# A change to a kernel

A Trainium2 kernel in Tile. Each change is traced through the code before it is run; then its result is given, and at the end why.

## The inputs

From the reference program:

~~~python
D_MODEL = 1024
BATCH = 1
SEQ = 1024
DEPTH = 2
MLA_HEADS = 8
QK_NOPE_DIM = 128
QK_ROPE_DIM = 64
V_HEAD_DIM = 128
Q_LORA_RANK = 384
KV_LORA_RANK = 256
ROPE_THETA = 10000.0
Q_BLOCK = 128
FOURIER_GROUPS = 4
FOURIER_GROUP_DIM = 128
FOURIER_WIDTH = FOURIER_GROUPS * FOURIER_GROUP_DIM
EVEN_IN_WIDTH = Q_LORA_RANK + KV_LORA_RANK + QK_ROPE_DIM + FOURIER_WIDTH
EVEN_MIX_WIDTH = MLA_HEADS * V_HEAD_DIM + FOURIER_WIDTH
SGU_CHUNK = 128
SGU_GROUPS = 8
SGU_WIDTH = 2 * D_MODEL
SGU_GROUP_DIM = SGU_WIDTH // SGU_GROUPS
D_FF = ((8 * D_MODEL + 3 * 256 - 1) // (3 * 256)) * 256
N_EVEN = (DEPTH + 1) // 2
N_ODD = DEPTH // 2
DN_ALPHA = (2 * DEPTH) ** 0.25
DN_BETA = (8 * DEPTH) ** -0.25
LN_EPS = 1e-5
RMS_EPS = 1e-6
kernel_name = "hybrid_mla_fnet_sgu_deepnorm_encoder"
_drawn_inputs = setup_inputs
def setup_inputs(seed: int = 0) -> dict:
    key = jax.random.key(seed)
    ks = jax.random.split(key, 24)
    def nrm(k, shape, scale):
        return jax.random.normal(k, shape, jnp.float32) * scale
    def gain(k, shape):
        return 1.0 + 0.02 * jax.random.normal(k, shape, jnp.float32)
    def small(k, shape):
        return 0.02 * jax.random.normal(k, shape, jnp.float32)
    E, O, L = N_EVEN, N_ODD, DEPTH
    return {
        "x": jax.random.normal(ks[0], (BATCH, SEQ, D_MODEL), jnp.float32),
        "even_w_in": nrm(ks[1], (E, D_MODEL, EVEN_IN_WIDTH), D_MODEL ** -0.5),
        "even_q_norm": gain(ks[2], (E, Q_LORA_RANK)),
        "even_w_uq": nrm(ks[3], (E, Q_LORA_RANK, MLA_HEADS * (QK_NOPE_DIM + QK_ROPE_DIM)), Q_LORA_RANK ** -0.5),
        "even_kv_norm": gain(ks[4], (E, KV_LORA_RANK)),
        "even_w_uk": nrm(ks[5], (E, KV_LORA_RANK, MLA_HEADS * QK_NOPE_DIM), KV_LORA_RANK ** -0.5),
        "even_w_uv": nrm(ks[6], (E, KV_LORA_RANK, MLA_HEADS * V_HEAD_DIM), KV_LORA_RANK ** -0.5 * DN_BETA),
        "even_w_out": nrm(ks[7], (E, EVEN_MIX_WIDTH, D_MODEL), EVEN_MIX_WIDTH ** -0.5 * DN_BETA),
        "odd_w_in": nrm(ks[8], (O, D_MODEL, 2 * SGU_WIDTH), D_MODEL ** -0.5),
        "odd_sgu_norm_g": gain(ks[9], (O, SGU_WIDTH)),
        "odd_sgu_norm_b": small(ks[10], (O, SGU_WIDTH)),
        "odd_w_spatial": nrm(ks[11], (O, SGU_GROUPS, SGU_CHUNK, SGU_CHUNK), SGU_CHUNK ** -0.5),
        "odd_b_spatial": gain(ks[12], (O, SGU_GROUPS, SGU_CHUNK)),
        "odd_w_out": nrm(ks[13], (O, SGU_WIDTH, D_MODEL), SGU_WIDTH ** -0.5 * DN_BETA),
        "mix_ln_g": gain(ks[14], (L, D_MODEL)),
        "mix_ln_b": small(ks[15], (L, D_MODEL)),
        "ffn_w_gate": nrm(ks[16], (L, D_MODEL, D_FF), D_MODEL ** -0.5),
        "ffn_w_up": nrm(ks[17], (L, D_MODEL, D_FF), D_MODEL ** -0.5 * DN_BETA),
        "ffn_w_down": nrm(ks[18], (L, D_FF, D_MODEL), D_FF ** -0.5 * DN_BETA),
        "ffn_ln_g": gain(ks[19], (L, D_MODEL)),
        "ffn_ln_b": small(ks[20], (L, D_MODEL)),
    }
def setup_inputs(seed=0):
    import zlib
    import numpy as np
    out = dict(_drawn_inputs(seed))
    spreads = {}
    factors = {'even_q_norm': 8.0,
     'even_w_uq': 5.425,
     'even_kv_norm': 8.0,
     'even_w_uk': 5.743,
     'even_w_uv': 4.923,
     'odd_sgu_norm_g': 8.0,
     'odd_sgu_norm_b': 8.0,
     'odd_b_spatial': 8.0}
    for name, (base, spread) in spreads.items():
        noise = np.random.default_rng([zlib.crc32(name.encode()), seed]).standard_normal(out[name].shape)
        drawn = base * np.exp(spread * noise) if base else spread * noise
        out[name] = __import__('jax').numpy.asarray(drawn.astype(out[name].dtype))
    for name, factor in factors.items():
        out[name] = (out[name] * factor).astype(out[name].dtype)
    return out
~~~

## The kernel

This version passes the check below. Parts that the changes do not touch are left out, as marked.

~~~python
import math
from contextlib import ExitStack
import numpy as np
import concourse.bass as bass
import concourse.tile as tile
from concourse import mybir
from concourse.masks import make_identity
F32 = mybir.dt.float32
F32R = mybir.dt.float32r
AF = mybir.ActivationFunctionType
ALU = mybir.AluOpType
AX = mybir.AxisListType
P = 128
D = 1024
S = 1024
NT = S // P
HEADS = 8
QL = 384
KVL = 256
NOPE = 128
ROPE = 64
FG = 4
FD = 128
DFF = 2816
SGU = 2048
ALPHA = 4.0 ** 0.25
LN_EPS = 1e-5
RMS_EPS = 1e-6
QUICK = 6
LAG = 3
SCALE = (NOPE + ROPE) ** -0.5
# ... lines 32 to 60 left out
    def cols(w, width=P, kn=8):
        k, n = w.shape
        w = w.reshape(k // (kn * P), kn, P, n // width, width).transpose(3, 0, 2, 1, 4)
        return c(w.reshape(-1, P, kn * width))
# ... lines 65 to 99 left out
class Trunk:
    def __init__(self, tc, aps, out, dump=None, upto=99):
        self.tc, self.nc, self.a, self.out = tc, tc.nc, aps, out
        self.dump, self.upto = dump or {}, upto
        self.uid = 0
    def name(self, s):
        self.uid += 1
        return f"{s}{self.uid}"
    def pool(self, name, side, bufs=1):
        return self.tc.tile_pool(name=self.name(name), bufs=bufs, side=side, reuse_waits="tile")
    def sub(self, out, a, b):
        self.nc.vector.tensor_tensor(out, a, b, op=ALU.subtract)
    def split(self, hi, lo, src, eng=None):
        self.nc.scalar.copy(hi, src)
        (eng or self.nc.vector).tensor_tensor(lo, src, hi.bitcast(F32), op=ALU.subtract)
    def mm3(self, ps, l, r, start, stop):
        (lh, ll), (rh, rl) = l, r
        mm = self.nc.tensor.matmul
        mm(ps, lh, rh, start=start, stop=False)
        mm(ps, lh, rl, start=False, stop=False)
        mm(ps, ll, rh, start=False, stop=stop)
    def mm_bank(self, shape=(P, 512)):
        return self.ps.tile(list(shape), F32, tag="mm", name=self.name("mm"), bufs=4)
    def s_bank(self, shape=(P, 2, 512)):
        return self.ps.tile(list(shape), F32, tag="S", name=self.name("S"), bufs=2)
    def raw(self, src):
        nraw, _, width = self.wbufs
        r = self.wp.tile([P, width], F32, tag="raw", name=self.name("raw"), bufs=nraw)
        r = r[:, :src.shape[1]]
        self.last_x = self.nc.sync.dma_start(r, src).ins
        return r
    def unit(self, src, kn=None, eng=None):
        r = self.raw(src)
        n = src.shape[1]
        hi, lo = (t[:, :n] for t in self.wpair())
        self.split(hi, lo, r, eng)
        if kn is None:
            return hi, lo
        return tuple(t.rearrange("p (k c) -> p k c", k=kn) for t in (hi, lo))
    def open_weights(self, es, raw, split, width=1024):
        self.wp = es.enter_context(self.pool("wts", "left"))
        self.wbufs = raw, split, width
        self.wcycle, self.wcount = [(self.wp, split)], 0
    def more_weights(self, es, side, n):
        b = (self.wp, self.wbufs[1])
        x = (es.enter_context(self.pool("wtx", side)), n)
        self.wcycle, self.wcount = ([b, b, x] if n == 2 else [b, b, b, b, x]), 0
    def less_weights(self):
        self.wcycle, self.wcount = self.wcycle[:1], 0
    def wpair(self):
        pool, bufs = self.wcycle[self.wcount % len(self.wcycle)]
        self.wcount += 1
        return tuple(pool.tile([P, 1024], F32R, tag=t, name=self.name(t), bufs=bufs) for t in ("whi", "wlo"))
    def to_xT(self, src, t, xT, small=False):
        nc = self.nc
        hi, lo = xT[t // 4]
        c = slice((t % 4) * P, (t % 4 + 1) * P)
        n = 4 if small else 8
        for k0 in range(0, 8, n):
            ps = self.mm_bank((P, 4, P)) if small else self.s_bank((P, 8, P))
            for k in range(n):
                nc.tensor.transpose(ps[:, k, :], src[:, (k0 + k) * P:(k0 + k + 1) * P], self.ident)
            self.split(hi[:, k0:k0 + n, c], lo[:, k0:k0 + n, c], ps)
    def xT_tiles(self, pool):
        return [tuple(pool.tile([P, 8, 512], F32R, tag=f"x{h}{b}", name=self.name("xT")) for h in "hl") for b in range(2)]
    def projT(self, ps, u, xT, tb, off=0, kn=8, width=P):
        hi, lo = u
        xh, xl = xT[tb]
        for k in range(kn):
            c = slice(off, off + width)
            self.mm3(ps, (hi[:, k, c], lo[:, k, c]), (xh[:, k, :], xl[:, k, :]), k == 0, k == kn - 1)
    def dstep(self, pages, units, first, end=None):
        nc = self.nc
        n = len(pages)
        for t in range(NT):
            for c in range(2):
                ps = self.mm_bank()
                tc_, cc = slice(t * P, (t + 1) * P), slice(c * 512, (c + 1) * 512)
                for i, ((ph, pl), (wh, wl)) in enumerate(zip(pages, units)):
                    self.mm3(ps, (ph[:, tc_], pl[:, tc_]), (wh[:, cc], wl[:, cc]), i == 0, i == n - 1)
                if first:
                    nc.vector.scalar_tensor_tensor(self.acc[t][:, cc], self.acc[t][:, cc], ALPHA, ps, ALU.mult, ALU.add)
                else:
                    nc.vector.tensor_tensor(self.acc[t][:, cc], self.acc[t][:, cc], ps, op=ALU.add)
            if end is None:
                continue
            gb, xT, store, ahead = end
            self.ln_tile(self.acc[t], gb, t, xT is None)
            if store is not None:
                store(t)
            if t == 3 and ahead is not None:
                self.ahead = ahead()
            if xT is not None and t >= LAG:
                self.to_xT(self.acc[t - LAG], t - LAG, xT)
        if end is not None and end[1] is not None:
            self.pending = [lambda t=t: self.to_xT(self.acc[t], t, end[1], True) for t in range(NT - LAG, NT)]
    def pend(self):
        if self.pending:
            self.pending.pop(0)()
    def load_gb(self, pool, layer, i):
        g, b = self.a["ln_g"][layer, i], self.a["ln_b"][layer, i]
        gt = pool.tile([P, D], F32, tag="g", name=self.name("g"))
        bt = pool.tile([P, D], F32, tag="b", name=self.name("b"))
        self.nc.sync.dma_start(gt, g.partition_broadcast(P))
        self.nc.sync.dma_start(bt, b.partition_broadcast(P))
        return gt, bt
    def rstd_of(self, out, var, eps, mul=None):
        nc = self.nc
        n = out.shape[1]
        if mul is None:
            nc.vector.tensor_scalar(out, var, eps, None, op0=ALU.add)
        else:
            nc.vector.tensor_scalar(out, var, mul, eps, op0=ALU.mult, op1=ALU.add)
        nc.gpsimd.tensor_tensor(out, out, self.mhalf[:, :n], op=ALU.pow)
    def ln_tile(self, x, gb, t, final):
        nc = self.nc
        st = self.small.tile([P, 2, 6], F32, tag="st", name=self.name("st"))
        mv = self.small.tile([P, 2], F32, tag="mv", name=self.name("mv"))
        rs = self.small.tile([P, 1], F32, tag="rs", name=self.name("rs"))
# ... lines 219 to 222 left out
        if final or t >= QUICK:
            n = 512 if final and t == NT - 1 else D
            for c in range(0, D, n):
                c = slice(c, c + n)
                nc.vector.scalar_tensor_tensor(x[:, c], x[:, c], mv[:, 0:1], gb[0][:, c], ALU.subtract, ALU.mult)
                nc.vector.scalar_tensor_tensor(x[:, c], x[:, c], rs, gb[1][:, c], ALU.mult, ALU.add)
                if final:
                    nc.sync.dma_start(self.out[0, t * P:(t + 1) * P, c], x[:, c])
            return
        nm = self.small.tile([P, 1], F32, tag="lm", name=self.name("lm"))
        nc.vector.tensor_scalar(nm, mv[:, 0:1], rs, -1.0, op0=ALU.mult, op1=ALU.mult)
        nc.scalar.activation(x, x, AF.Identity, bias=nm, scale=rs)
        nc.vector.tensor_tensor(x, x, gb[0], op=ALU.mult)
        nc.gpsimd.tensor_tensor(x, x, gb[1], op=ALU.add)
    def run(self):
        tc, nc, a = self.tc, self.nc, self.a
        with ExitStack() as top:
            self.ps = top.enter_context(tc.tile_pool(name="psum", bufs=2, space=bass.MemoryType.PSUM))
            dr = top.enter_context(tc.tile_pool(name="dram", bufs=1, space=bass.MemoryType.DRAM))
            cp = top.enter_context(self.pool("const", "left"))
            self.small = top.enter_context(self.pool("small", "left", bufs=4))
            self.ident = cp.tile([P, P], F32, name="ident")
            make_identity(nc, self.ident)
            self.ones = cp.tile([P, P], F32, name="ones")
            nc.vector.memset(self.ones, 1.0)
            nc.scalar.copy(self.small.tile([P, 1], F32, tag="nm", name="warm"), self.ones[:, 0:1])
            self.mhalf = cp.tile([P, 8], F32, name="mhalf")
            nc.vector.memset(self.mhalf, -0.5)
            mix = [dr.tile([P, S], F32, name=f"mix{i}") for i in range(12)]
            xs = [dr.tile([P, D], F32, name=f"xs{i}") for i in range(NT)]
            self.pending, self.ahead = [], None
            self.even_front(mix)
            if self.upto <= 1:
                return
            self.open_weights(top, 3, 4)
            self.open_weights(top, 3, 4)
            with ExitStack() as e1:
                xp = e1.enter_context(self.pool("xT1", "right"))
                late = ExitStack()
                with ExitStack() as e2:
                    self.more_weights(e2, "left", 2)
                    self.mlp_pools(e2, "left", late, "right")
                    xT = self.out_proj(mix, xp)
                    xT2 = self.xT_tiles(xp)
                    store = lambda t: nc.gpsimd.dma_start(xs[t], self.acc[t])
                    self.ffn(0, xT, xT2, store, lambda: [self.unit(a["o_v"][i], 4, nc.gpsimd) for i in range(2)])
                self.less_weights()
                vt = self.pool("vt", "left")
                tpages = self.odd_front(xT2, vt.__enter__(), late)
            with ExitStack() as e2:
                self.more_weights(e2, "right", 1)
                self.mlp_pools(e2, "right", e2, "right")
                for t in range(NT):
                    nc.gpsimd.dma_start(self.acc[t], xs[t])
                self.odd_out(tpages, vt)
                self.ffn(1, self.xT3, None, None, None)
                self.xp3.__exit__(None, None, None)
    def dump_tiles(self, name, tiles):
        if name in self.dump:
            for i, t in enumerate(tiles):
                self.nc.sync.dma_start(self.dump[name][i * P:(i + 1) * P, :], t)
    def mlp_pools(self, es, side, late, late_side):
        self.hp = es.enter_context(self.pool("h", side, bufs=4))
        ap = es.enter_context(self.pool("acc", side))
        lp = late.enter_context(self.pool("acl", late_side))
        self.acc = [(ap if t < NT - LAG else lp).tile([P, D], F32, name=self.name("acc")) for t in range(NT)]
        self.gbp = es.enter_context(self.pool("gb", side))
        self.tp = es.enter_context(self.pool("mt", side, bufs=2))
    def hpair(self):
        return tuple(self.hp.tile([P, S], F32R, tag=t, name=self.name(t)) for t in ("hhi", "hlo"))
    def even_front(self, mix):
        nc, a = self.nc, self.a
        col = lambda i: self.unit(a["w_in"][i], 8)
        with ExitStack() as keep:
            self.open_weights(keep, 3, 3)
            cn = keep.enter_context(self.pool("cn", "left"))
            rc = cn.tile([P, S], F32, name="rope_c")
            rs = cn.tile([P, S], F32, name="rope_s")
            pair = lambda n: (cn.tile([P, S], F32R, name=n + "h"), cn.tile([P, S], F32R, name=n + "l"))
            cq = [pair(f"cq{i}") for i in range(3)]
            ckv = [pair(f"ckv{i}") for i in range(2)]
            kr = pair("kr")
            gq = cn.tile([P, 3], F32, name="gq")
            gkv = cn.tile([P, 2], F32, name="gkv")
            with ExitStack() as fs:
                fp = fs.enter_context(self.pool("fefo", "left"))
                fe = [fp.tile([P, 512], F32, name=f"fe{i}") for i in range(FG)]
                fo = [fp.tile([P, 512], F32, name=f"fo{i}") for i in range(FG)]
                f512 = fp.tile([P, FG], F32, name="f512")
                chan = fp.tile([P, 2, 66], F32, name="chan")
                with ExitStack() as es:
                    xp = es.enter_context(self.pool("xT0", "right"))
                    xT = self.xT_tiles(xp)
                    rp = es.enter_context(self.pool("craw", "right"))
                    craw = lambda: rp.tile([P, S], F32, tag="craw", name=self.name("craw"), bufs=3)
                    def load_x(tb, kc):
                        r = self.raw(a["xT"][tb, kc]) if tb else craw()
                        if tb == 0:
                            nc.sync.dma_start(r, a["xT"][tb, kc])
                        r = r.rearrange("p (k c) -> p k c", k=2)
                        hi, lo = xT[tb]
                        k = slice(kc * 2, kc * 2 + 2)
                        self.split(hi[:, k, :], lo[:, k, :], r)
                    first = [self.wpair()]
                    r0 = self.wp.tile([P, 1024], F32, tag="raw", name=self.name("raw"), bufs=3)
                    r1 = self.wp.tile([P, 1024], F32, tag="raw", name=self.name("raw"), bufs=3)
                    for h in range(2):
                        c = slice(h * 512, h * 512 + 512)
                        nc.sync.dma_start(r0[:, c], a["w_in"][0][:, c])
                        nc.sync.dma_start(r1[:, c], a["xT"][0, 0][:, c])
# ... lines 333 to 335 left out
                    load_x(0, 1)
                    first.append(col(1))
                    load_x(0, 2)
                    load_x(0, 3)
                    first.append(col(2))
                    nc.gpsimd.dma_start(gq, a["g_q"])
                    nc.gpsimd.dma_start(gkv, a["g_kv"])
                    nc.vector.tensor_scalar(gq, gq, SCALE, None, op0=ALU.mult)
                    kvr = [craw(), craw()]
                    for tb in range(2):
                        c = slice(tb * 512, (tb + 1) * 512)
                        pss = [self.mm_bank() for _ in first]
                        for k in range(8):
                            if tb == 1 and k % 2 == 0:
                                load_x(1, k // 2)
                            xh, xl = xT[tb]
                            for ps, (hi, lo) in zip(pss, first):
                                self.mm3(ps, (hi[:, k, :], lo[:, k, :]), (xh[:, k, :], xl[:, k, :]), k == 0, k == 7)
                        for i in range(2):
                            nc.scalar.copy(kvr[i][:, c], pss[i])
                        if tb == 0:
                            kr0 = self.rotate_a(rp, pss[2])
                            continue
                        with self.tc.issue_after(self.last_x):
                            nc.sync.dma_start(rc, a["t_rope_c"])
                            nc.sync.dma_start(rs, a["t_rope_s"])
                            nc.sync.dma_start(chan, a["t_chan"].rearrange("p (b c) -> p b c", b=2))
                        c0 = slice(0, 512)
                        rr = self.rotate_b(kr0, rc[:, c0], rs[:, c0])
                        self.split(kr[0][:, c0], kr[1][:, c0], rr)
                        rr = self.rotate(rp, pss[2], rc[:, c], rs[:, c])
                        self.split(kr[0][:, c], kr[1][:, c], rr)
                    def fold(g):
                        u = col(6 + g)
                        up = rp.tile([P, 512], F32, tag="fr", name=self.name("fr"), bufs=2)
                        ps0, ps1 = self.mm_bank(), self.mm_bank()
                        self.projT(ps0, u, xT, 0)
                        self.projT(ps1, u, xT, 1)
                        nc.scalar.copy(up, ps1)
                        rev = up[:, 511:0:-1]
                        nc.vector.tensor_tensor(fe[g][:, 1:512], ps0[:, 1:512], rev, op=ALU.add)
                        nc.vector.tensor_tensor(fo[g][:, 1:512], ps0[:, 1:512], rev, op=ALU.subtract)
                        nc.vector.tensor_copy(fe[g][:, 0:1], ps0[:, 0:1])
                        nc.vector.memset(fo[g][:, 0:1], 0.0)
                        nc.vector.tensor_copy(f512[:, g:g + 1], up[:, 0:1])
                    qr = []
                    def q_latent(i):
                        u = col(3 + i)
                        qr.append(craw())
                        for tb in range(2):
                            ps = self.mm_bank()
                            self.projT(ps, u, xT, tb)
                            nc.scalar.copy(qr[i][:, tb * 512:(tb + 1) * 512], ps)
                    kv = self.rms(kvr, gkv, ckv, rp)
                    next(kv)
                    fold(0)
                    next(kv)
                    q_latent(0)
                    next(kv)
                    q_latent(1)
                    q_latent(2)
                    qn = self.rms(qr, gq, cq, rp)
                    next(qn)
                    fold(1)
                    next(qn)
                    fold(2)
                    next(qn)
                    fold(3)
                self.fourier(fe, fo, f512, chan, mix)
            self.attention(cq, ckv, kr, rc, rs, mix)
    def rotate_a(self, pool, ps):
        nc = self.nc
        t = pool.tile([P, 512], F32, tag="rt", name=self.name("rt"))
        w = pool.tile([P, 512], F32, tag="rw", name=self.name("rw"))
        nc.scalar.copy(t, ps)
        for b in range(4):
            nc.sync.dma_start(w[b * 32:(b + 1) * 32, :], t[(b ^ 1) * 32:((b ^ 1) + 1) * 32, :])
        return t, w
    def rotate_b(self, tw, c, s):
        nc = self.nc
        t, w = tw
        nc.gpsimd.tensor_tensor(t, t, c, op=ALU.mult)
        nc.gpsimd.tensor_tensor(w, w, s, op=ALU.mult)
        nc.vector.tensor_tensor(t, t, w, op=ALU.add)
        return t
    def rotate(self, pool, ps, c, s):
        return self.rotate_b(self.rotate_a(pool, ps), c, s)
    def rms(self, craw, gain, dst, rp):
        nc, n = self.nc, len(craw)
        sq = [rp.tile([P, S], F32, tag="sq", name=self.name("sq"), bufs=2) for i in range(2)]
        for i in range(n):
            nc.scalar.square(sq[min(i, 1)], craw[i])
            if i > 0:
                nc.gpsimd.tensor_tensor(sq[0], sq[0], sq[1], op=ALU.add)
        yield
        ms = self.mm_bank((P, NT, 2))
        for t in range(NT):
            nc.tensor.matmul(ms[:, t, :], sq[0][:, t * P:(t + 1) * P], self.ones[:, :2], start=True, stop=True)
        msb = self.small.tile([P, NT], F32, tag="ms", name=self.name("msb"))
        self.rstd_of(msb, ms[:, :, 0], RMS_EPS, mul=1.0 / (n * P))
        dgs = [rp.tile([P, 4, P], F32, tag=t, name=self.name("dg")) for t in ("rt", "rw")]
        for t in range(NT):
            nc.vector.tensor_scalar(dgs[t // 4][:, t % 4, :], self.ident, msb[:, t:t + 1], None, op0=ALU.mult)
        yield
        for tb in range(2):
            c = slice(tb * 512, (tb + 1) * 512)
            ps = self.mm_bank()
            nc.tensor.matmul(ps, self.ones, dgs[tb].rearrange("p t c -> p (t c)"), start=True, stop=True)
            for i in range(n):
                nc.vector.scalar_tensor_tensor(craw[i][:, c], craw[i][:, c], gain[:, i:i + 1], ps, ALU.mult, ALU.mult)
                self.split(dst[i][0][:, c], dst[i][1][:, c], craw[i][:, c])
        yield
    def fourier(self, fe, fo, f512, chan, mix):
        nc, a = self.nc, self.a
        H = FD // 2
        with ExitStack() as es:
            gp = es.enter_context(self.pool("gf", "right"))
            T = lambda shape, dt, name: gp.tile(shape, dt, name=self.name(name))
# ... lines 454 to 458 left out
            one = T([1, 2], F32R, "one")
            nc.gpsimd.dma_start(alt_f, a["t_alt"])
            nc.gpsimd.dma_start(altc_f, a["t_altc"])
            nc.vector.tensor_copy(alt, alt_f)
            nc.vector.tensor_copy(altc, altc_f)
            nc.vector.tensor_copy(one, self.ones[0:1, 0:2])
            gst, gstm = pair([1, FG * H], "gst"), pair([1, FG], "gstm")
            for k, src in ((0, fe), (1, fo)):
# ... lines 467 to 523 left out
            for i in range(2):
                for j in range(2):
                    y = gp.tile([P, S], F32, tag="yT", name=self.name("yT"), bufs=3)
# ... lines 527 to 529 left out
                    nc.vector.tensor_copy(y[:, 512:513], pc[:, i, 0:1])
                    page = mix[8 + 2 * i + j]
                    if j == 0:
                        nc.sync.dma_start(page, y)
                    else:
                        for x in range(2):
                            nc.sync.dma_start(page[x * H + 1:(x + 1) * H, :], y[x * H + 1:(x + 1) * H, :])
                            nc.sync.dma_start(page[x * H:x * H + 1, :], ym[2 * i + x:2 * i + x + 1, :])
    def attention(self, cq, ckv, kr, rc, rs, mix):
        nc, a = self.nc, self.a
        with ExitStack() as es:
            ap = es.enter_context(self.pool("attn", "right"))
            T = lambda shape, dt, tag, bufs=1: ap.tile(shape, dt, tag=tag, name=self.name(tag), bufs=bufs)
            st = {}
            def weights(hp):
                st[hp] = {"ur": self.unit(a["w_uqr"][hp], 3), "un": self.unit(a["w_uqn"][hp], 3), "ukv": self.unit(a["w_ukv"][hp], 2)}
            def up(ps, u, n, c, src, tb):
                s = slice(tb * 512, (tb + 1) * 512)
                for k in range(n):
                    self.mm3(ps, (u[0][:, k, c], u[1][:, k, c]), (src[k][0][:, s], src[k][1][:, s]), k == 0, k == n - 1)
            def rope(hp, tb):
                d = st[hp]
                if tb == 0:
                    d["qs"] = [T([P, S], F32R, "qs", 3) for h in range(2)]
                s = slice(tb * 512, (tb + 1) * 512)
                ps = self.mm_bank()
                up(ps, d["ur"], 3, slice(0, P), cq, tb)
                d["rot"] = self.rotate_a(ap, ps)
            def rope2(hp, tb):
                d = st[hp]
                s = slice(tb * 512, (tb + 1) * 512)
                rr = self.rotate_b(d["rot"], rc[:, s], rs[:, s])
                lo = T([P, 512], F32R, "rl")
                for h in range(2):
                    p = slice(h * 64, (h + 1) * 64)
                    qs = d["qs"][h]
                    self.split(qs[p, s], lo[p, :], rr[p, :])
                    o = slice((1 - h) * 64, (2 - h) * 64)
                    nc.sync.dma_start(qs.bitcast(F32)[o, s], lo.bitcast(F32)[p, :])
            def qk(hp, h, which, tb):
                d = st[hp]
                if tb == 0:
                    d[which, h] = tuple(T([P, S], F32R, f"{which}{x}{h}") for x in "hl")
                s = slice(tb * 512, (tb + 1) * 512)
                c = slice(h * P, (h + 1) * P)
                ps = self.mm_bank()
                if which == "q":
                    up(ps, d["un"], 3, c, cq, tb)
                else:
                    up(ps, d["ukv"], 2, c, ckv, tb)
                self.split(d[which, h][0][:, s], d[which, h][1][:, s], ps)
            def val(hp, t2):
                d = st[hp]
                if t2 == 0:
                    d["v"] = [tuple(T([P, NT, P], F32R, f"v{x}", 3) for x in "hl") for h in range(2)]
                ps = self.mm_bank((P, 2, 256))
                u = d["ukv"]
                for i in range(2):
                    s = slice((t2 * 2 + i) * P, (t2 * 2 + i + 1) * P)
                    for k in range(2):
                        self.mm3(ps[:, i, :], (ckv[k][0][:, s], ckv[k][1][:, s]), (u[0][:, k, 256:512], u[1][:, k, 256:512]), k == 0, k == 1)
                for h in range(2):
                    vh, vl = d["v"][h]
                    tt = slice(t2 * 2, t2 * 2 + 2)
                    self.split(vh[:, tt, :], vl[:, tt, :], ps[:, :, h * P:(h + 1) * P])
            def scores(hp, h, qt):
                d = st[hp]
                s = slice(qt * P, (qt + 1) * P)
                sc = self.s_bank()
                q, kk, qs = d["q", h], d["k", h], d["qs"][h]
                passes = [(q[0], kk[0]), (q[0], kk[1]), (q[1], kk[0]), (qs, kr[0]), (qs, kr[1])]
                for kb in range(2):
                    for i, (l, r) in enumerate(passes):
                        nc.tensor.matmul(sc[:, kb, :], l[:, s], r[:, kb * 512:(kb + 1) * 512], start=i == 0, stop=i == 4)
                nm = self.small.tile([P, 1], F32, tag="nm", name=self.name("nm"))
                den = self.small.tile([P, 1], F32, tag="den", name=self.name("den"))
                nc.vector.tensor_reduce(nm, sc, axis=AX.XY, op=ALU.max, negate=True)
                p = T([P, S], F32, "p", 2)
                nc.scalar.activation(p, sc.rearrange("p a b -> p (a b)"), AF.Exp, bias=nm, accum_out=den)
                nc.vector.reciprocal(den, den)
                nc.vector.tensor_scalar(p, p, den, None, op0=ALU.mult)
                d["p", h, qt] = p
            def turn(hp, h, qt):
                d = st[hp]
                if qt % 2 == 0:
                    d["pt"] = [tuple(T([P, 4, 256], F32R, f"pt{x}", 3) for x in "hl") for half in range(2)]
                p, pt = d.pop(("p", h, qt)), d["pt"]
                for half in range(2):
                    ps = self.mm_bank((P, 4, P))
                    for k in range(4):
                        kt = half * 4 + k
                        nc.tensor.transpose(ps[:, k, :], p[:, kt * P:(kt + 1) * P], self.ident)
                    o = slice((qt % 2) * P, (qt % 2 + 1) * P)
                    self.split(pt[half][0][:, :, o], pt[half][1][:, :, o], ps)
                if qt % 2 == 1:
                    d["ptr", h, qt // 2] = pt
            def pv(hp, h, qb):
                d = st[hp]
                if qb % 2 == 0:
                    d["page", h] = T([P, 512], F32, "page")
                page, pt = d["page", h], d.pop(("ptr", h, qb))
                ps = self.mm_bank((P, 256))
                vh, vl = d["v"][h]
                for kt in range(NT):
                    ph, pl = (t[:, kt % 4, :] for t in pt[kt // 4])
                    self.mm3(ps, (vh[:, kt, :], vl[:, kt, :]), (ph, pl), kt == 0, kt == NT - 1)
                nc.scalar.copy(page[:, (qb % 2) * 256:(qb % 2 + 1) * 256], ps)
                if qb % 2 == 1:
                    nc.gpsimd.dma_start(mix[hp * 2 + h][:, (qb // 2) * 512:(qb // 2 + 1) * 512], page)
            def front(hp):
                qks = [lambda tb=tb, w=w: qk(hp, 0, w, tb) for w in "qk" for tb in range(2)]
                return [lambda: rope(hp, 0), qks[0], lambda: rope2(hp, 0), lambda: rope(hp, 1), qks[1], lambda: rope2(hp, 1), qks[2], qks[3]] + [lambda t=t: val(hp, t) for t in range(4)]
            def back(hp):
                return [lambda tb=tb, w=w: qk(hp, 1, w, tb) for w in "qk" for tb in range(2)]
            items = [(hp, h, qt) for hp in range(HEADS // 2) for h in range(2) for qt in range(NT)]
            weights(0)
            for f in front(0):
                f()
            side = []
            for i in range(len(items) + 3):
                if i < len(items):
                    hp, h, qt = items[i]
                    if qt == 0 and h == 0:
                        side += back(hp)
                    if qt == 0 and h == 1 and hp + 1 < HEADS // 2:
                        weights(hp + 1)
                        side += front(hp + 1)
                    scores(hp, h, qt)
                    left = max(1, NT - 1 - qt)
                    for _ in range(-(-len(side) // left)):
                        side.pop(0)()
                if 1 <= i <= len(items):
                    turn(*items[i - 1])
                if i >= 3 and (i - 3) % 2 == 1:
                    hp, h, qt = items[i - 3]
                    pv(hp, h, qt // 2)
        self.dump_dram("mix", mix)
    def dump_dram(self, name, tiles):
        if name in self.dump:
            for i, t in enumerate(tiles):
                self.nc.sync.dma_start(self.dump[name][i * P:(i + 1) * P, :], t)
    def out_proj(self, mix, xp):
        nc, a = self.nc, self.a
        for t in range(NT):
            nc.gpsimd.dma_start(self.acc[t], a["x"][t * P:(t + 1) * P, :])
        gb = self.load_gb(self.gbp, 0, 0)
        xT = self.xT_tiles(xp)
        order = [8, 9, 10, 11, 0, 1, 2, 3, 4, 5, 6, 7]
        groups = [order[i:i + 2] for i in range(0, 8, 2)] + [order[8:]]
        for gi, ks in enumerate(groups):
            pages, units = [], []
            for k in ks:
                units.append(self.unit(a["w_out"][k]))
                r = self.raw(mix[k])
                h = self.hpair()
                self.split(h[0], h[1], r)
                pages.append(h)
            end = (gb, xT, None, lambda: self.first_units(0, 2)) if gi == len(groups) - 1 else None
            self.dstep(pages, units, gi == 0, end)
        self.dump_tiles("x0", self.acc)
        return xT
    def first_units(self, layer, n):
        return [self.unit(self.a[w][layer, 0], 8, self.nc.gpsimd) for w in ("w_gate", "w_up")[:n]]
    def ffn(self, layer, xT, xT_next, store, ahead):
        nc, a = self.nc, self.a
        wg, wu, wd = a["w_gate"][layer], a["w_up"][layer], a["w_down"][layer]
        gb = self.load_gb(self.gbp, layer, 1)
        pages = {}
        def gate_up(js):
            us = []
            for j in js:
                pages[j] = self.hpair()
                for w in (wg, wu):
                    if self.ahead:
                        us.append(self.ahead.pop(0))
                    else:
                        us.append(self.unit(w[j], 8, nc.gpsimd if self.pending else None))
            for tb in range(2):
                for i, j in enumerate(js):
                    ps = self.s_bank()
                    self.projT(ps[:, 0, :], us[2 * i], xT, tb)
                    self.pend()
                    self.projT(ps[:, 1, :], us[2 * i + 1], xT, tb)
                    self.pend()
                    c = slice(tb * 512, (tb + 1) * 512)
                    sg = self.tp.tile([P, 512], F32, tag="sg", name=self.name("sg"))
                    nc.scalar.activation(sg, ps[:, 0, :], AF.Silu)
                    nc.vector.tensor_tensor(sg, sg, ps[:, 1, :], op=ALU.mult)
                    self.split(pages[j][0][:, c], pages[j][1][:, c], sg)
        nj = DFF // P
        groups = [(j, j + 1) for j in range(0, nj - 4, 2)] + [tuple(range(nj - 4, nj))]
        gate_up((0, 1))
        done = 2
        for gi, js in enumerate(groups):
            while done < min(nj, js[-1] + 2):
                gate_up((done,))
                done += 1
            units = [self.unit(wd[j]) for j in js]
            end = (gb, xT_next, store, ahead) if gi == len(groups) - 1 else None
            self.dstep([pages[j] for j in js], units, gi == 0, end)
    def odd_front(self, xT, vp, late):
        nc, a = self.nc, self.a
        with ExitStack() as es:
            sp = es.enter_context(self.pool("stat", "left"))
            T = lambda shape, dt, tag, bufs=1: sp.tile(shape, dt, tag=tag, name=self.name(tag), bufs=bufs)
            V = lambda: vp.tile([P, 2048], F32, tag="vt", name=self.name("vt"), bufs=9)
            st = T([P, NT, 8, 6], F32, "st")
            vs, units = [], {}
            def v_tiles(g, ts):
                if g not in units:
                    units[g] = self.ahead or [self.unit(a["o_v"][g * 2 + i], 4, nc.gpsimd if g == 1 else None) for i in range(2)]
                    self.ahead = None
                    vs.append(V().rearrange("p (n c) -> p n c", n=NT))
                for t in ts:
                    ps = self.mm_bank((P, 256))
                    xh, xl = xT[t // 4]
                    s = slice((t % 4) * P, (t % 4 + 1) * P)
                    for k in range(8):
                        wh, wl = units[g][k // 4]
                        self.mm3(ps, (xh[:, k, s], xl[:, k, s]), (wh[:, k % 4, :], wl[:, k % 4, :]), k == 0, k == 7)
                    nc.scalar.activation(vs[g][:, t, :], ps, AF.Gelu)
# ... lines 751 to 764 left out
            T = lambda shape, dt, tag, bufs=1: op.tile(shape, dt, tag=tag, name=self.name(tag), bufs=bufs)
# ... lines 766 to 804 left out
        groups = [(j, j + 1) for j in range(0, 12, 2)] + [(12, 13, 14, 15)]
        for gi, js in enumerate(groups):
# ... lines 807 to 819 left out
def trunk(tc, aps, out, dump=None, upto=99):
    Trunk(tc, aps, out, dump, upto).run()
def kernel(**inputs):
    import concourse.bacc as bacc
    from concourse.bass_utils import run_bass_kernel_spmd
    nc = bacc.Bacc("TRN2", target_bir_lowering=False, num_devices=1)
    arrays = {**layouts(inputs), **tables()}
    aps = {n: nc.dram_tensor(n, v.shape, mybir.dt.from_np(v.dtype), kind="ExternalInput").ap() for n, v in arrays.items()}
    out = nc.dram_tensor("out", (1, S, D), F32, kind="ExternalOutput").ap()
    with tile.TileContext(nc) as tc:
        trunk(tc, aps, out)
    r = run_bass_kernel_spmd(nc, [arrays], core_ids=[0])
    return r.results[0]["out"]
~~~

## The check

Each version is built for the chip and then run in the instruction-level simulator with its race detector on. The run must end, and the outputs must be finite and agree with the reference within bounds. A version can fail by a data race, a semaphore race, a deadlock, NaN or inf, wrong values, a read of memory that it has not written, or a refusal by the build. The simulator fills memory that was never written with NaN and refuses most reads of bytes that still belong to an earlier tile. Tile gives a tile its slot at its first write; tiles of one tag take their slots in the order in which the code first writes them, while other ready work may be reordered; a deadlock over slots is found when the kernel is built.

## Change 1, to the kernel above

~~~diff
--- before.py
+++ after.py
@@ -240,6 +240,7 @@
             self.ps = top.enter_context(tc.tile_pool(name="psum", bufs=2, space=bass.MemoryType.PSUM))
             dr = top.enter_context(tc.tile_pool(name="dram", bufs=1, space=bass.MemoryType.DRAM))
             cp = top.enter_context(self.pool("const", "left"))
+            self.open_weights(top, 3, 4)
             self.small = top.enter_context(self.pool("small", "left", bufs=4))
             self.ident = cp.tile([P, P], F32, name="ident")
             make_identity(nc, self.ident)
@@ -254,8 +255,6 @@
             self.even_front(mix)
             if self.upto <= 1:
                 return
-            self.open_weights(top, 3, 4)
-            self.open_weights(top, 3, 4)
             with ExitStack() as e1:
                 xp = e1.enter_context(self.pool("xT1", "right"))
                 late = ExitStack()
@@ -294,7 +293,6 @@
         nc, a = self.nc, self.a
         col = lambda i: self.unit(a["w_in"][i], 8)
         with ExitStack() as keep:
-            self.open_weights(keep, 3, 3)
             cn = keep.enter_context(self.pool("cn", "left"))
             rc = cn.tile([P, S], F32, name="rope_c")
             rs = cn.tile([P, S], F32, name="rope_s")
@@ -365,11 +363,13 @@
                         self.split(kr[0][:, c0], kr[1][:, c0], rr)
                         rr = self.rotate(rp, pss[2], rc[:, c], rs[:, c])
                         self.split(kr[0][:, c], kr[1][:, c], rr)
-                    def fold(g):
+                    def fold(g, between=None):
                         u = col(6 + g)
                         up = rp.tile([P, 512], F32, tag="fr", name=self.name("fr"), bufs=2)
                         ps0, ps1 = self.mm_bank(), self.mm_bank()
                         self.projT(ps0, u, xT, 0)
+                        if between is not None:
+                            next(between)
                         self.projT(ps1, u, xT, 1)
                         nc.scalar.copy(up, ps1)
                         rev = up[:, 511:0:-1]
@@ -388,7 +388,7 @@
                             nc.scalar.copy(qr[i][:, tb * 512:(tb + 1) * 512], ps)
                     kv = self.rms(kvr, gkv, ckv, rp)
                     next(kv)
-                    fold(0)
+                    fold(0, kv)
                     next(kv)
                     q_latent(0)
                     next(kv)
@@ -396,7 +396,7 @@
                     q_latent(2)
                     qn = self.rms(qr, gq, cq, rp)
                     next(qn)
-                    fold(1)
+                    fold(1, qn)
                     next(qn)
                     fold(2)
                     next(qn)
@@ -414,7 +414,7 @@
     def rotate_b(self, tw, c, s):
         nc = self.nc
         t, w = tw
-        nc.gpsimd.tensor_tensor(t, t, c, op=ALU.mult)
+        nc.vector.tensor_tensor(t, t, c, op=ALU.mult)
         nc.gpsimd.tensor_tensor(w, w, s, op=ALU.mult)
         nc.vector.tensor_tensor(t, t, w, op=ALU.add)
         return t
@@ -422,15 +422,17 @@
         return self.rotate_b(self.rotate_a(pool, ps), c, s)
     def rms(self, craw, gain, dst, rp):
         nc, n = self.nc, len(craw)
-        sq = [rp.tile([P, S], F32, tag="sq", name=self.name("sq"), bufs=2) for i in range(2)]
-        for i in range(n):
-            nc.scalar.square(sq[min(i, 1)], craw[i])
-            if i > 0:
-                nc.gpsimd.tensor_tensor(sq[0], sq[0], sq[1], op=ALU.add)
-        yield
         ms = self.mm_bank((P, NT, 2))
-        for t in range(NT):
-            nc.tensor.matmul(ms[:, t, :], sq[0][:, t * P:(t + 1) * P], self.ones[:, :2], start=True, stop=True)
+        for tb in range(2):
+            c = slice(tb * 512, (tb + 1) * 512)
+            sq = [rp.tile([P, 512], F32, tag=t, name=self.name("sq")) for t in ("rt", "rw")]
+            for i in range(n):
+                nc.scalar.square(sq[min(i, 1)], craw[i][:, c])
+                if i > 0:
+                    nc.vector.tensor_tensor(sq[0], sq[0], sq[1], op=ALU.add)
+            yield
+            for t in range(4):
+                nc.tensor.matmul(ms[:, tb * 4 + t, :], sq[0][:, t * P:(t + 1) * P], self.ones[:, :2], start=True, stop=True)
         msb = self.small.tile([P, NT], F32, tag="ms", name=self.name("msb"))
         self.rstd_of(msb, ms[:, :, 0], RMS_EPS, mul=1.0 / (n * P))
         dgs = [rp.tile([P, 4, P], F32, tag=t, name=self.name("dg")) for t in ("rt", "rw")]
@@ -559,13 +561,13 @@
                 d = st[hp]
                 s = slice(tb * 512, (tb + 1) * 512)
                 rr = self.rotate_b(d["rot"], rc[:, s], rs[:, s])
-                lo = T([P, 512], F32R, "rl")
+                lo = d["rot"][1]
                 for h in range(2):
                     p = slice(h * 64, (h + 1) * 64)
                     qs = d["qs"][h]
                     self.split(qs[p, s], lo[p, :], rr[p, :])
                     o = slice((1 - h) * 64, (2 - h) * 64)
-                    nc.sync.dma_start(qs.bitcast(F32)[o, s], lo.bitcast(F32)[p, :])
+                    nc.sync.dma_start(qs.bitcast(F32)[o, s], lo[p, :])
             def qk(hp, h, which, tb):
                 d = st[hp]
                 if tb == 0:
@@ -625,17 +627,14 @@
                     d["ptr", h, qt // 2] = pt
             def pv(hp, h, qb):
                 d = st[hp]
-                if qb % 2 == 0:
-                    d["page", h] = T([P, 512], F32, "page")
-                page, pt = d["page", h], d.pop(("ptr", h, qb))
+                page, pt = T([P, 256], F32, "page"), d.pop(("ptr", h, qb))
                 ps = self.mm_bank((P, 256))
                 vh, vl = d["v"][h]
                 for kt in range(NT):
                     ph, pl = (t[:, kt % 4, :] for t in pt[kt // 4])
                     self.mm3(ps, (vh[:, kt, :], vl[:, kt, :]), (ph, pl), kt == 0, kt == NT - 1)
-                nc.scalar.copy(page[:, (qb % 2) * 256:(qb % 2 + 1) * 256], ps)
-                if qb % 2 == 1:
-                    nc.gpsimd.dma_start(mix[hp * 2 + h][:, (qb // 2) * 512:(qb // 2 + 1) * 512], page)
+                nc.scalar.copy(page, ps)
+                nc.sync.dma_start(mix[hp * 2 + h][:, qb * 256:(qb + 1) * 256], page)
             def front(hp):
                 qks = [lambda tb=tb, w=w: qk(hp, 0, w, tb) for w in "qk" for tb in range(2)]
                 return [lambda: rope(hp, 0), qks[0], lambda: rope2(hp, 0), lambda: rope(hp, 1), qks[1], lambda: rope2(hp, 1), qks[2], qks[3]] + [lambda t=t: val(hp, t) for t in range(4)]
@@ -647,6 +646,8 @@
                 f()
             side = []
             for i in range(len(items) + 3):
+                if i == len(items) - 5:
+                    self.ahead = [(self.unit(a["w_out"][k]), self.unit(mix[k])) for k in (8, 9)]
                 if i < len(items):
                     hp, h, qt = items[i]
                     if qt == 0 and h == 0:
@@ -679,6 +680,11 @@
         for gi, ks in enumerate(groups):
             pages, units = [], []
             for k in ks:
+                if self.ahead:
+                    u, h = self.ahead.pop(0)
+                    units.append(u)
+                    pages.append(h)
+                    continue
                 units.append(self.unit(a["w_out"][k]))
                 r = self.raw(mix[k])
                 h = self.hpair()
~~~

### Trace

**Step 1. Hunks in order.**
- `run`, first and second hunk: `open_weights(top, 3, 4)` now comes once, between `const` and `small`; the two later calls go. It sets pool `wts`, `wbufs`, `wcycle`, `wcount`.
- `even_front`: its own `open_weights(keep, 3, 3)` goes.
- `fold(g, between=None)`: a generator step falls between `projT(ps0...)` and `projT(ps1...)`; used with `kv` and `qn`.
- `rotate_b`: the first multiply moves from gpsimd to vector.
- `rms`: squares in halves of 512, in tags `rt`/`rw`; tag `sq` goes; one more yield; the add moves to vector.
- `rope2`: `lo` is the `rw` tile (F32) in place of tag `rl` (F32R).
- `pv`: `page` is [P,256], stored at each `qb`, on sync.
- Attention loop: at `i == 59`, four units go into `self.ahead`.
- `out_proj`: takes these for its first two pages.

**Step 2. Pool order.** Left stack: const, wts, small, then cn, fefo. Closing `keep` closes only cn; `top` closes small, then wts. `more_weights` reads `self.wp` and `self.wbufs[1]` = 4, both set. `even_front` takes `raw` with `bufs=3` directly, which equals `wbufs[0]`. `self.pending, self.ahead = [], None` runs before `even_front`, so it does not erase what attention sets. Nesting holds.

**Step 3. Does attention still fit?** Bytes per partition:
- wts: 3 x 4096 + 4 x 8192 = 45056.
- cn: rc and rs 8192, cq 24576, ckv 16384, kr 8192, which makes 57344; gq and gkv padded to 32 each, 64.
- const: 512 + 512 + 32 = 1056.
- small, printed tags nm, den, ms, mv, rs, lm at 32 x 4 and st at 64 x 4: 768 + 256 = 1024.
- attn: qs 12288, q/k pages 8 x 4096 = 32768, vh/vl 24576, pth/ptl 24576, p 8192, page 1024, rt and rw 4096, which makes 107520.

The sum is 45056 + 57344 + 64 + 1056 + 1024 + 107520 = 212064. The Trainium skill's SBUF page gives 224 KiB less 16 KiB of DMA scratch, about 208 KiB, or about 212,800. There remain about 750 bytes. Further `small` tags may stand in the left-out lines; each of 32 bytes costs 128, so a few more would still fit. Tight, but inside on the printed lines.

**Step 4. The other phases.** Projection: wts 44 KiB, cn 56, fefo 16 plus about 0.6, xT 64, craw 12, fr 4, rt/rw 4: 200.6 KiB plus about 2. The removed `sq` (8 KiB) pays for the fourth pair. In fourier `gf` is partly left out and wts grows by 8 KiB; about 89 KiB remain for `gf`. Its total cannot be formed. The MLP phase has the same written pool (3, 4) as before.

**Step 5. Generator count.** `rms` now yields after squares tb 0, squares tb 1, the dgs, and the end: four. For `kv`: `next`, inside `fold(0, kv)`, `next`, and `next` after `q_latent(0)`: four. The last stands before `q_latent(1)`, which needs the slot of `kvr[0]` among three craws, and the final stage is its last reader. For `qn`: `next`, inside `fold(1, qn)`, `next`, and `next` after `fold(2)`: four. All of `cq` is written before attention.

**Step 6. Are `rt`/`rw` overwritten while needed?** First writes to `rt` in order: kr0, rotate of tb 1, sq0 of half 0, sq0 of half 1, dgs[0]. The matmuls that read half 0 come right after the first yield and before the squares of half 1. The matmuls of half 1 precede the dgs. `rw`: sq[1] is last read by the vector add, before its successor. For n = 3, `sq[1]` is rewritten at i = 2 after the add of i = 1, an ordinary tracked WAR. The kv dgs are consumed before qn's squares are issued. No tile needs a slot whose last reader is issued later.

**Step 7. PSUM.** `ms` is called first but written first after ps0: order ps0, ms, ps1, three of four `mm` banks. Does ms wait for anything behind it? Its matmuls need the half-0 squares; ps1 follows. PE waits, ACT squares half 1 without needing ps1. No cycle. Each ms matmul is a closed single with `start=True` on its own columns `tb * 4 + t`, 0 to 7. A later start clears bits, not data, as the PSUM page of the Trainium skill states, so columns 0 to 3 survive. `rstd_of` reads `ms[:, :, 0]` after all eight.

**Step 8. Engines.** The added vector multiply and add read SBUF F32 tiles of equal shape starting at partition 0. Legal. gpsimd loses work and gains no PSUM operand.

**Step 9. `rope2`.** After `t = t + w`, `w` has no reader left. `split(qs[p, s], lo[p, :], rr[p, :])` writes lo[0:64] for h = 0 and lo[64:128] for h = 1; the DMAs send them to qs0[64:128] and qs1[0:64]. Both sides are F32, so nothing casts on the HWDGE queue. Is the missing F32R rounding harmful? `lo` is the residue of `rr` after `hi`, so a rounding difference concerns only its last bits. The destination was already written by a DMA as F32, so that producer does not change. The next `rotate_a` writes a new `rw`, whose slot waits for these DMAs; `rope(hp, 1)` follows `rope2(hp, 0)` in `front`, so no cycle arises.

**Step 10. `pv`.** qb = 0, 1, 2, 3 stores columns 0:256, 256:512, 512:768, 768:1024: the page is complete. One slot: the next copy waits for the previous DMA. The SP queue waits on a copy whose work is all issued earlier.

**Step 11. Units at i = 59.** 64 items; 64 - 5 = 59 is hp 3, h 1, qt 3. `weights(3)` was issued at i = 40; `front(3)` pops through 47. `back(3)` has four entries from i = 48, one each, finished at 51. No reader of the old pairs comes after 59, so four new pairs (w8, mix8, w9, mix9) fill the four slots of whi and wlo. Raws: four through three slots, each freed by its split. mix[8] and mix[9] are written in fourier: whole for j = 0; for j = 1 rows 1:64, 65:128, 0 and 64. The read is a tracked DRAM dependency.

**Step 12. Consumption.** The `order` list begins 8, 9; the pops yield (unit, page) as `u, h`. Slices [P,1024] F32R match `ph[:, tc_]` and `wh[:, cc]`. For 10, `self.ahead` is `[]` and the old path runs; the first base pair waits for the `dstep` of group 0, already issued. `ahead()` sets the list anew only in the last group, so `gate_up` never meets leftovers.

**Step 13. Weighing.** No certain fault was found. The riskiest new access is the preload at i = 59 into all four pairs, closed by `back(3)` ending at i = 51. The main exposure is space: about 750 bytes in attention and the unseen `gf` sum. The smaller `page` and the dropped `rl` bring attention under the limit. The forecast is that the version passes, with a refusal for space as the leading alternative.

Verdict before the run: it passes the check (chance of passing: 83 in 100).

### Result

The version deadlocked.

~~~text
DeadlockException: Deadlock detected!
Tile whi1683_11196 (needed by I-11198, InstTensorCopy from kernel.py::113) is waiting for a slot of tag 'whi' of pool 'wts2' (bufs=4); all of that tag's slots are held by whi1614_10460, whi1659_10838, whi1662_10844, whi1680_11190.
Tile raw1709_11646 (needed by I-11647, InstDMACopy from kernel.py::129) is waiting for a slot of tag 'raw' of pool 'wts2' (bufs=3); all of that tag's slots are held by raw1682_11194, raw1694_11417, raw1697_11423.
Tile mm1656_10822 (needed by I-10823, InstMatmult from kernel.py::161) is waiting for a slot of tag 'mm' of pool 'psum' (bufs=4); all of that tag's slots are held by mm1650_10700, mm1651_10727, mm1654_10768, mm1655_10795.
If the tiles on a line above must be live at the same time, raise bufs= for their tag or give some of them another tag.
  line 835, in kernel: with tile.TileContext(nc) as tc:
~~~

## Trying a fix

Banks `mm1650`, `mm1651`, `mm1654` and `mm1655` of `v_tiles` block the transpose of `mm1656` (line 161); the `whi` and `raw` waits follow. Their Gelu readers write the first `vt` tile. `ffn(0)` ends by preloading two `o_v` units. Before the change, 12 `w_out` units and 66 FFN units preceded them: 78 is 0 modulo 3, so `[b, b, x]` gave both `b`. Taking two `w_out` units from `self.ahead` leaves 76, giving `b` (`whi1614`) and `x`. `wtx` closes and `vt` likely takes its bytes, so the first Gelu waits for that `x` unit, which later token tiles still read; they need `mm` banks. The `self.ahead` branch of `out_proj` set it off. A repair must restore the phase; shifting the cycle keeps the preload. The `n == 1` cycle's count did not change.

~~~diff
--- before.py
+++ after.py
@@ -144,5 +144,5 @@
         b = (self.wp, self.wbufs[1])
         x = (es.enter_context(self.pool("wtx", side)), n)
-        self.wcycle, self.wcount = ([b, b, x] if n == 2 else [b, b, b, b, x]), 0
+        self.wcycle, self.wcount = ([x, b, b] if n == 2 else [b, b, b, b, x]), 0
     def less_weights(self):
         self.wcycle, self.wcount = self.wcycle[:1], 0
~~~

With `[x, b, b]`, counts 76 and 77 both give `b`, so no `o_v` unit lives in the closed `wtx`, and every unit from page 10 on has its pool of before the change. Page 10's weights take `x`; page 11's wait in `wts` only for group 0's `dstep`, issued earlier. Pool sizes do not change. What remains is a value or race fault in the other hunks, which the build stopped short of testing; that seems less likely than a pass. Chance of passing: 85 in 100.

The patched version was refused by the build.

~~~text
AssertionError: assertion failed: !self.released
  line 746, in v_tiles: units[g] = self.ahead or [self.unit(a["o_v"][g * 2 + i], 4, nc.gpsimd if g == 1 else None) for i in range(2)]
  line 134, in unit: hi, lo = (t[:, :n] for t in self.wpair())
  line 152, in wpair: return tuple(pool.tile([P, 1024], F32R, tag=t, name=self.name(t), bufs=bufs) for t in ("whi", "wlo"))
  line 152, in <genexpr>: return tuple(pool.tile([P, 1024], F32R, tag=t, name=self.name(t), bufs=bufs) for t in ("whi", "wlo"))
~~~

### A second try, on top of the first

The run shows that the first patch fell short: no deadlock is reported, but the patch itself broke something. `less_weights` keeps `self.wcycle[:1]`, taking the first entry to be `wts`. With `[x, b, b]` that entry is `x`, the pool `wtx`, which `e2` has closed by then. The next unit of `v_tiles` (line 746) reaches `wpair` (line 152), which asks the closed pool for a tile: `!self.released` fails. The diagnosis of the phase is not contradicted. A repair has to give the order x, b, b while entry 0 stays `b`: the list `[b, b, x]` with a starting count of 2 does so. Changing the slice in `less_weights` instead would tie it to one cycle's layout. The `n == 1` cycle keeps `b` first and count 0.

~~~diff
--- before.py
+++ after.py
@@ -144,5 +144,5 @@
         b = (self.wp, self.wbufs[1])
         x = (es.enter_context(self.pool("wtx", side)), n)
-        self.wcycle, self.wcount = ([x, b, b] if n == 2 else [b, b, b, b, x]), 0
+        self.wcycle, self.wcount = ([b, b, x], 2) if n == 2 else ([b, b, b, b, x], 0)
     def less_weights(self):
         self.wcycle, self.wcount = self.wcycle[:1], 0
~~~

Starting at 2, the 10 remaining `w_out` units and 66 FFN units bring the count to 78, so both preloaded `o_v` units fall on `b`, as before the change. `less_weights` again keeps `wts`, which stays open until `top` closes, and resets the count. Nothing is resized. The remaining risk is a value or race fault in the other hunks, which no run has yet reached. Chance of passing: 86 in 100.

The patched version passed the check.

The pass confirms the phase repair: both preloaded `o_v` units stay in `wts`. It cures the fault and takes back nothing of change 1. That `vt` takes the bytes of `wtx` rests on the nesting: `wtx` is the first left pool that `e2` opens, and `vt` the first left pool that the printed code opens after `e2` closes. No message prints an address, and lines 751 to 764, which stand in `odd_front`, are left out. The first try's "every unit from page 10 on has its pool of before the change" was false: under `[x, b, b]`, the `o_v` units after `less_weights` were asked of the closed `wtx`. "A repair must restore the phase" and "A repair has to give the order x, b, b" were too strict: it is enough that the preloaded pair stays out of `wtx`, and taking it straight from `wts` is another way. No hunk was tested alone, and the patched version was not run on a chip.

## Why change 1 failed

The deciding rule: a tile that takes the bytes of a closed pool waits for the last use of the tile that held them. A unit may therefore be read after its pool has closed, unless one of its readers cannot run until the waiting tile is written, as here. `wpair` does not look at how long a unit is read; it picks by `self.wcount % len(self.wcycle)`. Before the change only the total kept the `o_v` pair in `wts`. The refused first try adds a rule: `less_weights` keeps entry 0, so that entry must be a pool still open in `odd_front`.

On a chip. The build stops while the instructions are being ordered, so no program exists and nothing reaches a chip.

The trace in hindsight. Step 12 went wrong. It traced `u, h = self.ahead.pop(0)` for types and leftovers, but never asked what the `continue` does to `wcount`. It did not follow the two skipped `unit` calls past `out_proj`, though nothing resets the count before `less_weights`.

Step 4's "same written pool (3, 4) as before" was true of the pool but not of which pair each unit gets. No step visited `lambda: [self.unit(a["o_v"][i], 4, nc.gpsimd) for i in range(2)]`, whose units are read in `odd_front` after `e2` has closed. The printed code sufficed to count them.

A slip without effect stands in step 11: the twelve entries of `front(3)` are popped by i = 46, not 47. Step 13 named the preload at i = 59 as the riskiest access, but for its slots in attention; the fault lay in what its consumption does to the later count. Space was not the failure.

To carry over. When a change adds or drops calls to an allocator that rotates over pools by a running count, recount the phase at each later unit that outlives one of those pools. Check that it still falls in a pool that stays open until its last reader, or that no tile which takes its bytes must be written before that reader can run.
